# A change to a kernel

A Trainium2 kernel in Tile. Each change is traced through the code before it is run; then its result is given, and at the end why.

## The inputs

From the reference program:

~~~python
D_MODEL = 1024
BATCH = 1
SEQ = 1024
DEPTH = 1
M_HEADS = 4
M_QK = 128
M_V = 256
M_CHUNK = 128
A_HEADS = 8
A_DH = 64
A_DV = 2 * A_DH
Q_BLOCK = 128
ROPE_THETA = 10000.0
D_FF = 2816
CONV_W = 3
EPS = 1e-6
M_QK_W = M_HEADS * M_QK
M_V_W = M_HEADS * M_V
N_GATE = 4 * M_HEADS
A_QK_W = A_HEADS * 2 * A_DH
A_V_W = A_HEADS * A_DV
SPLITS = (M_QK_W, M_QK_W, M_V_W, M_V_W, N_GATE, A_QK_W, A_QK_W, A_V_W, D_MODEL, D_MODEL)
D_IN = sum(SPLITS)
kernel_name = "hybrid_mlstm_diffattn_convffn_encoder"
_first_inputs = setup_inputs
_narrow_inputs = setup_inputs
~~~

The reference program's inputs, by name, type and shape:

~~~text
x: float32 [1, 1024, 1024]
norm1: float32 [1, 1024]
w_in: float32 [1, 1024, 8208]
gate_bias: float32 [1, 16]
m_out_norm: float32 [1, 1024]
q_norm: float32 [1, 64]
k_norm: float32 [1, 64]
lam_q1: float32 [1, 64]
lam_k1: float32 [1, 64]
lam_q2: float32 [1, 64]
lam_k2: float32 [1, 64]
a_out_norm: float32 [1, 128]
p_a: float32 [1, 1024, 1024]
p_b: float32 [1, 1024, 1024]
w_o: float32 [1, 1024, 1024]
norm2: float32 [1, 1024]
w_up: float32 [1, 1024, 5632]
conv_w: float32 [1, 3, 1, 5632]
conv_b: float32 [1, 5632]
w_down: float32 [1, 2816, 1024]
~~~

## The kernel

This version passes the check below. Parts that the changes do not touch are left out, as marked.

~~~python
from contextlib import ExitStack
import numpy as np
import concourse.bass as bass
import concourse.tile as tile
from concourse import mybir
from concourse.masks import make_identity
from concourse._compat import with_exitstack
F32 = mybir.dt.float32
F32R = mybir.dt.float32r
AF = mybir.ActivationFunctionType
ALU = mybir.AluOpType
AX = mybir.AxisListType
PSUM = bass.MemoryType.PSUM
DRAM = bass.MemoryType.DRAM
P = 128
S = 1024
D = 1024
KT = D // P
NB = S // P
MH, MQK, MV = 4, 128, 256
AH, DH, DV = 8, 64, 128
DFF = 2816
NFF = DFF // P
EPS = 1e-6
LAM_INIT = 0.2
O_MQ, O_MK, O_MV, O_MO, O_MG = 0, 512, 1024, 2048, 3072
O_AQ, O_AK, O_AV, O_GA, O_GB = 3088, 4112, 5136, 6160, 7184
NEG = -1.0e30
def bc(ap, shape):
    return ap.broadcast_to(shape)
class Kern:
    def __init__(self, nc, tc, ctx, I):
        self.nc, self.tc, self.I = nc, tc, I
        self.wp = ctx.enter_context(tc.tile_pool(name="wp", bufs=1))
        self.cp = ctx.enter_context(tc.tile_pool(name="cp", bufs=1))
        self.dr = ctx.enter_context(tc.tile_pool(name="dr", bufs=1, space=DRAM))
        self.n = 0
    def nm(self, s):
        self.n += 1
        return f"{s}_{self.n}"
    def psum(self, ctx, small):
        self.pp = ctx.enter_context(self.tc.tile_pool(name=self.nm("pp"), bufs=1, space=PSUM))
        self.sm = small
    def big(self, dt=F32):
        return self.pp.tile([P, 1024], dt, tag="big", bufs=2, name=self.nm("big"))
    def small(self, dt=F32, tag="sm"):
        return self.pp.tile([P, 512], dt, tag=tag, bufs=self.sm[tag], name=self.nm(tag))
    def split(self, hi, lo, src, lo_eng=None):
        self.nc.scalar.copy(hi, src)
        (lo_eng or self.nc.vector).tensor_tensor(lo, src, hi.bitcast(F32), op=ALU.subtract)
    def wgran(self, loads, lo_eng=None):
        nc = self.nc
        raw = self.wp.tile([P, 1024], F32, tag="wraw", bufs=2, name=self.nm("wraw"))
        for view, src in loads:
            nc.sync.dma_start(view(raw), src)
        hi = self.wp.tile([P, 1024], F32R, tag="whi", bufs=3, name=self.nm("whi"))
        lo = self.wp.tile([P, 1024], F32R, tag="wlo", bufs=3, name=self.nm("wlo"))
        self.split(hi, lo, raw, lo_eng)
        return hi, lo
    def load_w(self, srcs, lo_eng=None):
        gr = []
        for g in range(2):
            loads, off = [], 0
            for s in srcs:
                n = s.shape[-1]
                loads.append((
                    lambda r, o=off, n=n: r.rearrange("p (k c) -> p k c", k=4)[:, :, o:o + n],
                    s[g * 512:(g + 1) * 512].rearrange("(k p) c -> p k c", p=P)))
                off += n
            hi, lo = self.wgran(loads, lo_eng)
            gr.append((hi.rearrange("p (k c) -> p k c", k=4), lo.rearrange("p (k c) -> p k c", k=4)))
        return lambda k: (gr[k // 4][0][:, k % 4], gr[k // 4][1][:, k % 4])
    def mm3(self, ps, a, b, start, stop):
        mm = self.nc.tensor.matmul
        mm(ps, a[0], b[0], start=start, stop=False)
        mm(ps, a[0], b[1], start=False, stop=False)
        mm(ps, a[1], b[0], start=False, stop=stop)
    def proj_cm(self, ps, w, c0, x, half):
        for _ in self.proj_cm_g(ps, w, c0, x, half):
            pass
    def proj_cm_g(self, ps, w, c0, x, half):
        t = slice(half * 512, half * 512 + 512)
        for k in range(KT):
            wh, wl = w(k)
            self.mm3(ps, (wh[:, c0:c0 + P], wl[:, c0:c0 + P]),
                     (x[0][k][:, t], x[1][k][:, t]), k == 0, k == KT - 1)
            if k % 2 == 1:
                yield
    def proj_tm(self, ps, w, x, blk):
        for _ in self.proj_tm_g(ps, w, x, blk):
            pass
    def proj_tm_g(self, ps, w, x, blk):
        t = slice(blk * P, blk * P + P)
        for k in range(KT):
            self.mm3(ps, (x[0][k][:, t], x[1][k][:, t]), w(k), k == 0, k == KT - 1)
            if k % 4 == 3:
                yield
def rstd_pow(K, out, ss, n, scr, width):
    K.nc.vector.tensor_scalar(scr, ss, 1.0 / n, EPS, op0=ALU.mult, op1=ALU.add)
    K.nc.gpsimd.tensor_tensor(out, scr, K.mhalf[:scr.shape[0], :width], op=ALU.pow)
def norm_transpose(K, xb, xT, gain, tmp, g4):
    nc = K.nc
    for half in range(2):
        xs = []
        for b4 in range(4):
            blk = half * 4 + b4
            x = xb(blk)
            ss = tmp.tile([P, 2], F32, tag="nss", bufs=4, name=K.nm("nss"))
            o = g4("nxs")
            nc.scalar.activation(o, x, AF.Square, accum_out=ss[:, 0:1])
            r = tmp.tile([P, 1], F32, tag="nr", bufs=4, name=K.nm("nr"))
            rstd_pow(K, r, ss[:, 0:1], D, ss[:, 1:2], 1)
            nc.vector.tensor_scalar(o, x, r, None, op0=ALU.mult)
            xs.append(o)
        for k in range(KT):
            ps = K.small()
            for b4 in range(4):
                nc.tensor.transpose(ps[:, b4 * P:(b4 + 1) * P], xs[b4][:, k * P:(k + 1) * P], K.ident)
            t = slice(half * 512, half * 512 + 512)
            nc.scalar.activation(xT[0][k][:, t], ps, AF.Copy, scale=gain[:, k:k + 1])
            nc.vector.scalar_tensor_tensor(xT[1][k][:, t], ps, gain[:, k:k + 1],
                                           xT[0][k][:, t].bitcast(F32), op0=ALU.mult, op1=ALU.subtract)
def mlstm(K, xn, gate_bias, ha_d):
    nc, tc, I = K.nc, K.tc, K.I
    w_in = I["w_in"][0]
    V, G, A, T = nc.vector, nc.gpsimd, nc.scalar, nc.tensor
    R = 36
    with tc.tile_pool(name="ml", bufs=1) as mp, ExitStack() as es:
        K.psum(es, {"sm": 4})
        def row(tag="rA", bufs=None):
            return mp.tile([R, 1024], F32, tag="r4", bufs=9, name=K.nm("row"))
        def c8(name):
            return mp.tile([R, 8], F32, tag=name, name=name)
        mom = K.cp.tile([P, 8], F32, tag="mom", name="mom")
        nc.sync.dma_start(mom, I["m_out_norm"][0].rearrange("(k p) -> p k", p=P))
        V.tensor_scalar(mom, mom, 0.5, None, op0=ALU.mult)
        graw = mp.tile([P, 8, 16], F32, tag="graw", name="graw")
        nc.sync.dma_start(graw, w_in[:, O_MG:O_MG + 16].rearrange("(k p) c -> p k c", p=P))
        gwh = K.wp.tile([P, 8, P], F32R, tag="whi", bufs=3, name="gwh")
        gwl = K.wp.tile([P, 8, P], F32R, tag="wlo", bufs=3, name="gwl")
        G.memset(gwh.bitcast(F32), 0.0)
        G.memset(gwl.bitcast(F32), 0.0)
        rb = mp.tile([R, 2], F32, tag="rb", name="rb")
        V.memset(rb, 0.0)
        for j, (src, dst) in enumerate(((0, 0), (8, 32), (4, 64), (12, 96))):
            A.copy(gwh[:, :, dst:dst + 4], graw[:, :, src:src + 4])
            V.tensor_tensor(gwl[:, :, dst:dst + 4], graw[:, :, src:src + 4],
                            gwh[:, :, dst:dst + 4].bitcast(F32), op=ALU.subtract)
            p0 = dst % 64
            nc.sync.dma_start(rb[p0:p0 + 4, j // 2:j // 2 + 1],
                              gate_bias[src:src + 4].rearrange("(p o) -> p o", o=1))
        gi, gf = row(), row()
        for half in range(2):
            ps = K.small()
            K.proj_cm(ps, lambda k: (gwh[:, k], gwl[:, k]), 0, xn, half)
            t = slice(half * 512, half * 512 + 512)
            A.activation(gi[:, t], ps[0:R], AF.Identity, bias=rb[:, 0:1])
            A.activation(gf[:, t], ps[64:64 + R], AF.Identity, bias=rb[:, 1:2])
        def ch(r):
            return r.rearrange("p (c l) -> p c l", l=P)
        FW, BW = slice(0, 4), slice(32, 36)
        rst, rneg = row(), row()
# ... lines 163 to 169 left out
        A.activation(e, e, AF.Exp, scale=-1.0)
        A.activation(e, e, AF.Ln, bias=1.0)
# ... lines 172 to 176 left out
        for t_ in (g, me, mn, mpv):
            G.memset(t_, 0.0)
        def scan(dst, a_, b_, rows, n, rev, op0, op1, init):
            s = slice(n - 1, None, -1) if rev else slice(0, n)
            V.tensor_tensor_scan(dst[rows, s], a_[rows, s], b_[rows, s], init, op0=op0, op1=op1)
# ... lines 182 to 199 left out
        def b8(t_):
            return bc(t_.rearrange("p (c o) -> p c o", o=1), [R, 8, P])
        nu = M
        V.tensor_tensor(ch(nu), ch(M), b8(mpv), op=ALU.max)
        u_d = K.dr.tile([R, 1024], F32, tag="u_d", name="u_d")
        iw_d = K.dr.tile([R, 1024], F32, tag="iw_d", name="iw_d")
        a1_d = K.dr.tile([R, 8], F32, tag="a1_d", name="a1_d")
# ... lines 207 to 213 left out
        V.tensor_tensor(e2, b, nu, op=ALU.add)
        A.activation(e2, e2, AF.Exp, scale=-1.0)
        V.tensor_tensor(ch(e1), ch(c), b8(gm), op=ALU.add)
        A.activation(e1, e1, AF.Exp)
        cols = []
        for nme, r_ in (("cT", c), ("e1T", e1), ("e2T", e2)):
            ps = K.small()
            for j in range(8):
                T.transpose(ps[:, j * R:(j + 1) * R], r_[:, j * P:(j + 1) * P], K.ident[:R, :R])
            t_ = mp.tile([P, 8, R], F32, tag=nme, name=nme)
            A.copy(t_.rearrange("p c r -> p (c r)"), ps[:, :8 * R])
            cols.append(t_)
        cT, e1T, e2T = cols
        a1b = mp.tile([P, 2, 32], F32, tag="a1b", name="a1b")
        for d in range(2):
            src = a1_d[32 * d:32 * d + 4, :].rearrange("r c -> (r c)").rearrange("(o n) -> o n", o=1)
            G.dma_start(a1b[:, d, :], bc(src, [P, 32]))
        def project(h):
            wqk = K.load_w([w_in[:, O_MQ + h * 128:O_MQ + h * 128 + 128], w_in[:, O_MK + h * 128:O_MK + h * 128 + 128]])
            qT = mp.tile([P, 1024], F32, tag="qT", bufs=2, name=K.nm("qT"))
            kT = mp.tile([P, 1024], F32, tag="kT", bufs=1, name=K.nm("kT"))
            for dst, c0, sc in ((qT, 0, 1.0), (kT, 128, MQK ** -0.5)):
                for half in range(2):
                    ps = K.small()
                    K.proj_cm(ps, wqk, c0, xn, half)
                    A.activation(dst[:, half * 512:half * 512 + 512], ps, AF.Copy, scale=sc)
            kt = mp.tile([P, 8, P], F32, tag="kt", bufs=2, name=K.nm("kt"))
            for half in range(2):
                ps = K.small()
                for j in range(4):
                    c_ = half * 4 + j
                    T.transpose(ps[:, j * P:(j + 1) * P], kT[:, c_ * P:(c_ + 1) * P], K.ident)
                A.copy(kt[:, half * 4:half * 4 + 4, :].rearrange("p c d -> p (c d)"), ps)
            wv = K.load_w([w_in[:, O_MV + h * MV:O_MV + (h + 1) * MV]])
            va = mp.tile([P, 8, MV + 1], F32, tag="va", bufs=2, name=K.nm("va"))
            G.memset(va[:, :, MV:MV + 1], 1.0)
            for bp in range(4):
                ps = K.small()
                for j in range(2):
                    K.proj_tm(ps[:, j * MV:(j + 1) * MV], wv, xn, bp * 2 + j)
                A.copy(va[:, bp * 2:bp * 2 + 2, 0:MV], ps.rearrange("p (j v) -> p j v", j=2))
            return qT, kT, kt, va
        def ogate(h):
            wo = K.load_w([w_in[:, O_MO + h * MV:O_MO + (h + 1) * MV]])
            t1 = mp.tile([P, 2, 1024], F32, tag="t1", bufs=1, name=K.nm("t1"))
            for cb in range(2):
                for half in range(2):
                    ps = K.small()
                    K.proj_cm(ps, wo, cb * P, xn, half)
                    A.activation(t1[:, cb, half * 512:half * 512 + 512], ps, AF.Tanh, scale=0.5)
            return t1
        def core(h, qT, kT, kt, va):
            st = K.big()
            for j in range(8):
                t = slice(j * P, (j + 1) * P)
                T.matmul(st[:, t], kT[:, t], qT[:, t], start=True, stop=True)
            dirs = []
            for d in range(2):
                rr = 32 * d + h
                pm = mp.tile([P, 1024], F32, tag="r4", bufs=9, name=K.nm("pm"))
# ... lines 274 to 281 left out
                qs = mp.tile([P, 1024], F32, tag="r4", bufs=9, name=K.nm("qs"))
                G.dma_start(qs, bc(iw_d[rr:rr + 1, :], [P, 1024]))
                G.tensor_tensor(qs, qT, qs, op=ALU.mult)
                kw = mp.tile([P, 8, P], F32, tag="r4", bufs=9, name=K.nm("kw"))
                V.tensor_tensor(kw, kt, bc(e1T[:, :, rr:rr + 1], [P, 8, P]), op=ALU.mult)
                dirs.append([pm, qs, kw, None])
            hs = mp.tile([P, 8, MV], F32, tag="hs", bufs=1, name=K.nm("hs"))
            for i in range(8):
                for d in range(2):
                    rr = 32 * d + h
                    pm, qs, kw, C = dirs[d]
                    j = i if d == 0 else 7 - i
                    t = slice(j * P, (j + 1) * P)
                    nps = K.small()
                    T.matmul(nps[:, :MV + 1], pm[:, t], va[:, j, :], start=True, stop=i == 0)
                    if i > 0:
                        T.matmul(nps[:, :MV + 1], qs[:, t], C, start=False, stop=True)
                    if i < 7:
                        kv = K.small()
                        T.matmul(kv[:, :MV + 1], kw[:, j, :], va[:, j, :], start=True, stop=True)
                        Cn = mp.tile([P, MV + 1], F32, tag="C", bufs=4, name=K.nm("C"))
                        if i == 0:
                            V.tensor_copy(Cn, kv[:, :MV + 1])
                        else:
                            V.scalar_tensor_tensor(Cn, C, a1b[:, d, h * 8 + j:h * 8 + j + 1], kv[:, :MV + 1],
                                                   op0=ALU.mult, op1=ALU.add)
                        dirs[d][3] = Cn
                    dn = mp.tile([P, 2], F32, tag="dn", bufs=4, name=K.nm("dn"))
# ... lines 310 to 317 left out
            ss = mp.tile([P, 16], F32, tag="mss", bufs=2, name=K.nm("mss"))
            junk = mp.tile([P, MV], F32, tag="mjunk", bufs=1, name=K.nm("mjunk"))
            for j in range(8):
                A.activation(junk, hs[:, j, :], AF.Square, accum_out=ss[:, j:j + 1])
            r8 = mp.tile([P, 8], F32, tag="mr8", bufs=2, name=K.nm("mr8"))
            rstd_pow(K, r8, ss[:, 0:8], MV, ss[:, 8:16], 8)
            for j in range(8):
                V.tensor_scalar(hs[:, j, :], hs[:, j, :], r8[:, j:j + 1], None, op0=ALU.mult)
            return hs
        def finish(h, hs, t1):
            for cb in range(2):
                for half in range(2):
                    t = slice(half * 512, half * 512 + 512)
                    ps = K.small()
                    for j in range(4):
                        T.transpose(ps[:, j * P:(j + 1) * P], hs[:, half * 4 + j, cb * P:(cb + 1) * P], K.ident)
                    V.tensor_scalar(t1[:, cb, t], t1[:, cb, t], 1.0, mom[:, 2 * h + cb:2 * h + cb + 1],
                                    op0=ALU.add, op1=ALU.mult)
                    V.tensor_tensor(t1[:, cb, t], t1[:, cb, t], ps, op=ALU.mult)
                nc.sync.dma_start(ha_d[(2 * h + cb) * P:(2 * h + cb + 1) * P, :], t1[:, cb, :])
        cur = project(0)
        for h in range(MH):
            hs = core(h, *cur)
            t1 = ogate(h)
            if h + 1 < MH:
                cur = project(h + 1)
            finish(h, hs, t1)
def attention(K, xn, hb_d, sig_d):
    nc, tc, I = K.nc, K.tc, K.I
    w_in = I["w_in"][0]
    V, G, A, T = nc.vector, nc.gpsimd, nc.scalar, nc.tensor
    with tc.tile_pool(name="at", bufs=1) as ap, ExitStack() as es:
        K.psum(es, {"pj": 1, "po": 1, "pt": 2})
        aon = ap.tile([P, 1], F32, tag="aon", name="aon")
        nc.sync.dma_start(aon, I["a_out_norm"][0].rearrange("(p o) -> p o", o=1))
        V.tensor_scalar(aon, aon, 1.0 - LAM_INIT, None, op0=ALU.mult)
        lq = ap.tile([P, 4, DH], F32, tag="gq", name="lq")
        for j, nme in enumerate(("lam_q1", "lam_k1", "lam_q2", "lam_k2")):
            nc.sync.dma_start(lq[:, j, :], bc(I[nme], [P, DH]))
        lam = ap.tile([P, 4], F32, tag="lam", name="lam")
# ... lines 358 to 363 left out
        cos = ap.tile([P, 8, 32], F32, tag="cos", name="cos")
        sin = ap.tile([P, 8, 2, 32], F32, tag="sin", name="sin")
        nc.sync.dma_start(cos, I["rope_cos"].rearrange("(b p) f -> p b f", p=P))
        nc.sync.dma_start(sin, I["rope_sin"].rearrange("(b p) (h f) -> p b h f", p=P, h=2))
        gq = ap.tile([P, 2, 2, DH], F32, tag="gq", name="gq")
        for c_ in range(2):
            nc.sync.dma_start(gq[:, 0, c_, :], bc(I["q_norm"], [P, DH]))
            nc.sync.dma_start(gq[:, 1, c_, :], bc(I["k_norm"], [P, DH]))
        V.tensor_scalar(gq[:, 0], gq[:, 0], DH ** -0.5, None, op0=ALU.mult)
        class Obj:
            pass
        def load_v(hp):
            o = Obj()
            o.w = K.load_w([w_in[:, O_AV + hp * 256:O_AV + hp * 256 + 256]], G)
            o.v = [(ap.tile([P, 8, DV], F32R, tag="vh", bufs=3, name=K.nm("vh")),
                    ap.tile([P, 8, DV], F32R, tag="vl", bufs=3, name=K.nm("vl"))) for _ in range(2)]
            return o
        def v_piece(o, bp):
            ps = K.small(tag="pj")
            for j in range(2):
                yield from K.proj_tm_g(ps[:, j * 256:(j + 1) * 256], o.w, xn, bp * 2 + j)
            p3 = ps.rearrange("p (j v) -> p j v", j=2)
            for hh in range(2):
                t = slice(bp * 2, bp * 2 + 2)
                K.split(o.v[hh][0][:, t, :], o.v[hh][1][:, t, :], p3[:, :, hh * DV:(hh + 1) * DV])
        def load_qk(h):
            o = Obj()
            o.w = K.load_w([w_in[:, O_AQ + h * 128:O_AQ + h * 128 + 128], w_in[:, O_AK + h * 128:O_AK + h * 128 + 128]], G)
            o.q, o.k, o.st = [], [], {}
            return o
        def qk_piece(o, bp):
            ps = K.small(tag="pj")
            for j in range(2):
                yield from K.proj_tm_g(ps[:, j * 256:(j + 1) * 256], o.w, xn, bp * 2 + j)
            raw = ap.tile([P, 512], F32, tag="raw", bufs=2, name=K.nm("raw"))
            A.copy(raw, ps)
            sq = ap.tile([P, 512], F32, tag="sq", bufs=1, name=K.nm("sq"))
            A.activation(sq, raw, AF.Square)
            G.tensor_tensor(raw.rearrange("p (b c) -> p b c", b=2), raw.rearrange("p (b c) -> p b c", b=2),
                            bc(gq.rearrange("p t c d -> p (t c d)").rearrange("p (o c) -> p o c", o=1), [P, 2, 256]),
                            op=ALU.mult)
            ss = ap.tile([P, 24], F32, tag="qss", bufs=2, name=K.nm("qss"))
            V.tensor_reduce(ss[:, 0:8], sq.rearrange("p (c d) -> p c d", d=DH), op=ALU.add, axis=AX.X)
            rstd_pow(K, ss[:, 16:24], ss[:, 0:8], DH, ss[:, 8:16], 8)
            r3 = raw.rearrange("p (c d) -> p c d", d=DH)
            V.tensor_tensor(r3, r3, bc(ss[:, 16:24].rearrange("p (c o) -> p c o", o=1), [P, 8, DH]), op=ALU.mult)
            m1 = ap.tile([P, 512], F32, tag="m1", bufs=1, name=K.nm("m1"))
            m2 = sq
            def v4(t_):
                return t_.rearrange("p (b g f) -> p b g f", b=2, g=8)
            def v5(t_):
                return t_.rearrange("p (b g h f) -> p b g h f", b=2, g=4, h=2)
            cb_ = cos[:, bp * 2:bp * 2 + 2].rearrange("p b (o f) -> p b o f", o=1)
            V.tensor_tensor(v4(m1), v4(raw), bc(cb_, [P, 2, 8, 32]), op=ALU.mult)
            for j in range(2):
                sb_ = sin[:, bp * 2 + j:bp * 2 + j + 1]
                G.tensor_tensor(v5(m2)[:, j], v5(raw)[:, j, :, ::-1, :], bc(sb_, [P, 4, 2, 32]), op=ALU.mult)
            V.tensor_tensor(m1, m1, m2, op=ALU.add)
            st = ap.tile([P, 2, 5, P], F32R, tag="st", bufs=2, name=K.nm("st"))
            x5 = m1.rearrange("p (b t c d) -> p b t c d", b=2, t=2, c=2)
            sg = st.rearrange("p b s (o d) -> p b (s o) d", d=DH)
            A.copy(sg[:, :, 0:4:3, :], x5[:, :, 0])
            V.tensor_tensor(sg[:, :, 1:3, :], x5[:, :, 0], sg[:, :, 0:4:3, :].bitcast(F32), op=ALU.subtract)
            for j in range(2):
                A.copy(sg[:, j, 4:8, :].rearrange("p (c o) d -> p c o d", o=2),
                       bc(x5[:, j, 1].rearrange("p c (o d) -> p c o d", o=1), [P, 2, 2, DH]))
            V.tensor_tensor(sg[:, :, 8:10, :], x5[:, :, 1], sg[:, :, 4:8:2, :].bitcast(F32), op=ALU.subtract)
            o.st[bp] = st
        def qk_turn(o, bp):
            st = o.st[bp]
            q_ = ap.tile([P, 2, 256], F32R, tag="qst", bufs=5, name=K.nm("qst"))
            if bp % 2 == 0:
                o.k.append(ap.tile([P, 3, 512], F32R, tag="kst", bufs=3, name=K.nm("kst")))
            ko = slice((bp % 2) * 256, (bp % 2) * 256 + 256)
            for s0, dst in ((0, q_[:, :, :]), (2, o.k[-1][:, 0:2, ko]), (4, o.k[-1][:, 2:3, ko])):
                n = 2 if s0 < 4 else 1
                pt = K.small(F32R, tag="pt")
                for s_ in range(n):
                    for j in range(2):
                        T.transpose(pt[:, s_ * 256 + j * P:s_ * 256 + (j + 1) * P], st[:, j, s0 + s_, :], K.identr)
                A.copy(dst, pt[:, :n * 256].rearrange("p (s t) -> p s t", s=n))
            o.q.append(q_)
        def soft(o, st, j):
            t = slice(j * P, (j + 1) * P)
            if j == 0:
                st.inv = ap.tile([P, 8], F32, tag="inv", bufs=3, name=K.nm("inv"))
            sm = ap.tile([P, 8], F32, tag="smx", bufs=3, name=K.nm("smx"))
            pt = []
            for c_ in range(2):
                sp = K.big()
                hr = slice(c_ * DH, c_ * DH + DH)
                for half in range(2):
                    out = sp[:, half * 512:half * 512 + 512]
                    T.matmul(out, o.q[st.qp][:, c_, t], o.k[half][:, c_, :], start=True, stop=False)
                    T.matmul(out, o.q[st.qp][hr, c_, t], o.k[half][hr, 2, :], start=False, stop=True)
                V.tensor_reduce(sm[:, c_:c_ + 1], sp, op=ALU.max, axis=AX.X, negate=True)
                p_ = ap.tile([P, 1024], F32, tag=f"p{c_}", bufs=3 - 2 * c_, name=K.nm("p"))
                A.activation(p_, sp, AF.Exp, bias=sm[:, c_:c_ + 1], accum_out=sm[:, 2 + c_:3 + c_])
                pt.append(p_)
            V.reciprocal(sm[:, 4:6], sm[:, 2:4])
            V.tensor_copy(st.inv[:, j:j + 1], sm[:, 4:5])
            V.scalar_tensor_tensor(sm[:, 6:7], sm[:, 5:6], lam[:, 2:3], sm[:, 2:3], op0=ALU.mult, op1=ALU.mult)
            V.scalar_tensor_tensor(pt[0], pt[1], sm[:, 6:7], pt[0], op0=ALU.mult, op1=ALU.add)
            st.w.append(pt[0])
        def step(h, qp):
            st = Obj()
            st.h, st.qp, st.w = h, qp, []
            st.inv = None
            return st
        po_t = K.small(tag="po")
        def av(st, hook):
# ... lines 475 to 478 left out
            def turn(kp):
                pt = K.small(tag="pt")
                for kk in range(2):
                    for j in range(2):
                        kb = kp * 2 + kk
                        T.transpose(pt[:, kk * 256 + j * P:kk * 256 + (j + 1) * P], st.w[j][:, kb * P:(kb + 1) * P], K.ident)
                wh = ap.tile([P, 512], F32R, tag="wTh", bufs=3, name=K.nm("wTh"))
                wl = ap.tile([P, 512], F32R, tag="wTl", bufs=3, name=K.nm("wTl"))
                K.split(wh, wl, pt)
                wT.append((wh, wl))
# ... lines 489 to 501 left out
            st.og = ap.tile([P, 256], F32, tag="og", bufs=2, name=K.nm("og"))
            st.osq = ap.tile([P, 256], F32, tag="osq", bufs=1, name=K.nm("osq"))
# ... lines 504 to 506 left out
        def tail1(st):
            po, inv = st.po, st.inv
            for j in range(2):
                T.matmul(po[:, j:j + 1], st.osq[:, j * P:(j + 1) * P], K.ones[:, 0:1], start=True, stop=True)
            V.tensor_tensor(inv[:, 2:4], inv[:, 0:2], inv[:, 0:2], op=ALU.mult)
            V.tensor_tensor(inv[:, 4:6], po[:, 0:2], inv[:, 2:4], op=ALU.mult)
            rstd_pow(K, inv[:, 2:4], inv[:, 4:6], DV, inv[:, 6:8], 2)
            V.tensor_tensor(inv[:, 2:4], inv[:, 2:4], inv[:, 0:2], op=ALU.mult)
            st.dg = []
            for j in range(2):
                dg = ap.tile([P, P], F32, tag="dg", bufs=2, name=K.nm("dg"))
                V.tensor_scalar(dg, K.ident, inv[:, 2 + j:3 + j], None, op0=ALU.mult)
                st.dg.append(dg)
        def tail2(st):
            po = st.po
            for j in range(2):
                T.matmul(po[:, j * P:(j + 1) * P], K.ones, st.dg[j], start=True, stop=True)
            V.tensor_tensor(st.og, st.og, po, op=ALU.mult)
            nc.sync.dma_start(hb_d[st.h * DV:(st.h + 1) * DV, st.qp * 256:st.qp * 256 + 256], st.og)
        gst = {}
        def gate_w(gg):
            if gg not in gst:
                off = (O_GA, O_GB)[gg // 4] + (gg % 4) * 256
                gst[gg] = K.load_w([w_in[:, off:off + 256]], G)
        def gate_piece(n):
            m, half = (n // 2) % 8, n % 2
            gidx = n // 16
            gate_w(n // 4)
            if n >= 16 and n % 4 == 2 and n < 28:
                gate_w(n // 4 + 1)
            ps = K.small(tag="pj")
            yield from K.proj_cm_g(ps, gst[n // 4], (m % 2) * P, xn, half)
            tg = ap.tile([P, 512], F32, tag="tg", bufs=1, name=K.nm("tg"))
            A.activation(tg, ps, AF.Tanh, scale=0.5)
            nc.sync.dma_start(sig_d[gidx][m * P:(m + 1) * P, half * 512:half * 512 + 512], tg)
        print("free", tile.free_sbuf_bytes_per_partition(tc))
        def run(g):
            for _ in g:
                pass
        def both(g1, g2):
            live = [g1, g2]
            while live:
                for g in list(live):
                    if next(g, live) is live:
                        live.remove(g)
        on = vn = None
        ng = 0
        def gates_n(n):
            nonlocal ng
            for _ in range(n):
                if ng < 32:
                    ng += 1
                    yield from gate_piece(ng - 1)
        def is_v(h):
            return h % 2 == 1 and h + 1 < AH
        def filler(h, n):
            nonlocal on, vn
            if n == 1 and h + 1 < AH:
                on = load_qk(h + 1)
            if n == 5 and h + 1 < AH:
                if is_v(h + 1):
                    vn = load_v((h + 2) // 2)
                else:
                    gate_w(ng // 4)
            if 2 <= n < 6:
                if h + 1 == AH:
                    yield from gates_n(2)
                else:
                    yield from qk_piece(on, n - 2)
                return
            hv, m = (h, n + 2) if n < 2 else (h + 1, n - 6)
            if is_v(hv):
                yield from v_piece(vn, m)
            else:
                yield from gates_n(2 if hv >= AH - 1 else 1)
        o = load_qk(0)
        for bp in range(4):
            run(qk_piece(o, bp))
            if bp:
                qk_turn(o, bp - 1)
        vo = load_v(0)
        run(v_piece(vo, 0))
        qk_turn(o, 3)
        steps = [step(i // 4, i % 4) for i in range(AH * 4)]
        soft(o, steps[0], 0)
        for bp in range(1, 4):
            run(v_piece(vo, bp))
        gate_w(0)
        run(gates_n(2))
        soft(o, steps[0], 1)
        for i in range(AH * 4):
            h, qp = i // 4, i % 4
            cur = steps[i]
            nxt = steps[i + 1] if i + 1 < len(steps) else None
            cur.v = vo.v[h % 2]
            if qp < 3:
                soft(o, nxt, 0)
# ... lines 604 to 612 left out
            else:
# ... lines 614 to 620 left out
                run(filler(h, 7))
                if on is not None:
                    soft(on, nxt, 1)
            if qp == 3:
                o, on = on, None
                if h % 2 == 1:
                    vo = vn
        tail2(steps[-1])
        run(gates_n(32))
        print("free at", tile.free_sbuf_bytes_per_partition(tc))
def merge_ffn(K, ha_d, hb_d, sig_d, out):
    nc, tc, I = K.nc, K.tc, K.I
    V, G, A, T = nc.vector, nc.gpsimd, nc.scalar, nc.tensor
    with tc.tile_pool(name="mf", bufs=1) as fp, ExitStack() as es:
        K.psum(es, {"sm": 4})
        def g4(name, dt=F32):
            return fp.tile([P, 1024], dt, tag="g4", bufs=43, name=K.nm(name))
        def h2(name):
            return [g4(name + "h", F32R) for _ in range(KT)], [g4(name + "l", F32R) for _ in range(KT)]
        def load_h(src, name):
            h = h2(name)
            for k in range(KT):
                raw = g4("hraw")
                nc.sync.dma_start(raw, src[k * P:(k + 1) * P, :])
                K.split(h[0][k], h[1][k], raw)
            return h
        ya = [None] * KT
        y = None
        for gidx, (src, pname) in enumerate(((ha_d, "p_a"), (hb_d, "p_b"))):
# ... lines 650 to 676 left out
        for half in range(2):
# ... lines 678 to 686 left out
        g2 = fp.tile([P, KT], F32, tag="g2", name="g2")
        nc.sync.dma_start(g2, I["norm2"][0].rearrange("(k p) -> p k", p=P))
        xn = h2("xn2")
        norm_transpose(K, lambda blk: acc[blk], xn, g2, fp, g4)
        ffn(K, fp, g4, acc, xn, out)
def ffn(K, fp, g4, acc, xn, out):
    nc, tc, I = K.nc, K.tc, K.I
    V, G, A, T = nc.vector, nc.gpsimd, nc.scalar, nc.tensor
    w_up, w_dn = I["w_up"][0], I["w_down"][0]
    cw = fp.tile([P, 3, 44], F32, tag="cw", name="cw")
    cb = fp.tile([P, 44], F32, tag="cb", name="cb")
    for t in range(3):
        nc.sync.dma_start(cw[:, t, :], I["conv_w"][0][t, 0].rearrange("(k p) -> p k", p=P))
    nc.sync.dma_start(cb, I["conv_b"][0].rearrange("(k p) -> p k", p=P))
    def conv(j, w, c0):
        u = K.big()
        for half in range(2):
            K.proj_cm(u[:, half * 512:half * 512 + 512], w, c0, xn, half)
        c = g4("cv")
        A.activation(c, u, AF.Identity, bias=cb[:, j:j + 1], scale=cw[:, 1, j:j + 1])
        V.scalar_tensor_tensor(c[:, 1:], u[:, :1023], cw[:, 0, j:j + 1], c[:, 1:], op0=ALU.mult, op1=ALU.add)
        V.scalar_tensor_tensor(c[:, :1023], u[:, 1:], cw[:, 2, j:j + 1], c[:, :1023], op0=ALU.mult, op1=ALU.add)
        return c
    def up(j):
        w = K.load_w([w_up[:, j * P:(j + 1) * P], w_up[:, DFF + j * P:DFF + (j + 1) * P]])
        g = conv(NFF + j, w, P)
        A.activation(g, g, AF.Gelu_apprx_tanh)
        a = conv(j, w, 0)
        V.tensor_tensor(a, a, g, op=ALU.mult)
        hh = g4("fhh", F32R)
        hl = g4("fhl", F32R)
        K.split(hh, hl, a)
        return hh, hl
# ... lines 720 to 740 left out
def encoder_block(ctx, tc, I, out):
    nc = tc.nc
    K = Kern(nc, tc, ctx, I)
    K.ident = K.cp.tile([P, P], F32, tag="ident", name="ident")
    make_identity(nc, K.ident)
    K.identr = K.cp.tile([P, P], F32R, tag="identr", name="identr")
    nc.scalar.copy(K.identr, K.ident)
    K.ones = K.cp.tile([P, P], F32, tag="ones", name="ones")
    nc.vector.memset(K.ones, 1.0)
    K.mhalf = K.cp.tile([P, 8], F32, tag="mhalf", name="mhalf")
    nc.vector.memset(K.mhalf, -0.5)
    g1 = K.cp.tile([P, KT], F32, tag="g1", name="g1")
    nc.sync.dma_start(g1, I["norm1"][0].rearrange("(k p) -> p k", p=P))
    ha_d = K.dr.tile([D, S], F32, tag="ha_d", name="ha_d")
    hb_d = K.dr.tile([D, S], F32, tag="hb_d", name="hb_d")
    sig_d = [K.dr.tile([D, S], F32, tag=f"sig{i}", name=f"sig{i}") for i in range(2)]
    xv = I["x"][0]
    stop = I.get("_stop")
    with tc.tile_pool(name="xp", bufs=1) as xp:
        xn = [[xp.tile([P, 1024], F32R, tag=f"xn{i}_{k}", name=f"xn{i}_{k}") for k in range(KT)] for i in range(2)]
        with tc.tile_pool(name="p0", bufs=1) as p0, ExitStack() as es:
            K.psum(es, {"sm": 4})
            def load_x(blk):
                t = p0.tile([P, 1024], F32, tag="x", bufs=4, name=K.nm("x"))
                nc.sync.dma_start(t, xv[blk * P:(blk + 1) * P, :])
                return t
            norm_transpose(K, load_x, xn, g1, p0, lambda n: p0.tile([P, 1024], F32, tag="nxs", bufs=4, name=K.nm(n)))
        mlstm(K, xn, I["gate_bias"][0], ha_d)
        if stop == "mlstm":
            nc.sync.dma_start(out, ha_d)
            return
        attention(K, xn, hb_d, sig_d)
        if stop == "attn":
            nc.sync.dma_start(out, hb_d)
            return
    merge_ffn(K, ha_d, hb_d, sig_d, out)
_INS = ["x", "norm1", "w_in", "gate_bias", "m_out_norm", "q_norm", "k_norm", "lam_q1", "lam_k1", "lam_q2",
        "lam_k2", "a_out_norm", "p_a", "p_b", "w_o", "norm2", "w_up", "conv_w", "conv_b", "w_down"]
def rope_const():
    pos = np.arange(S, dtype=np.float32)
    inv = np.float32(10000.0) ** (-np.arange(0, DH, 2, dtype=np.float32) / np.float32(DH))
    ang = pos[:, None] * inv[None, :].astype(np.float32)
    cos, sin = np.cos(ang).astype(np.float32), np.sin(ang).astype(np.float32)
    return cos, np.ascontiguousarray(np.concatenate([-sin, sin], axis=1))
def kernel(**inputs):
# ... lines 786 to 788 left out
    arrays, I = {}, {}
    data = {n: np.ascontiguousarray(inputs[n]) for n in _INS}
    data["rope_cos"], data["rope_sin"] = rope_const()
    for name, a in data.items():
        arrays[f"in_{name}_dram"] = a
        I[name] = nc.dram_tensor(f"in_{name}_dram", a.shape, mybir.dt.from_np(a.dtype), kind="ExternalInput").ap()
    out = nc.dram_tensor("out_dram", (1, S, D), F32, kind="ExternalOutput").ap()
# ... lines 796 to 800 left out
~~~

## The check

Each version is built for the chip and then run in the instruction-level simulator with its race detector on. The run must end, and the outputs must be finite and agree with the reference within bounds. A version can fail by a data race, a semaphore race, a deadlock, NaN or inf, wrong values, a read of memory that it has not written, or a refusal by the build. The simulator fills memory that was never written with NaN and refuses most reads of bytes that still belong to an earlier tile. Tile gives a tile its slot at its first write; tiles of one tag take their slots in the order in which the code first writes them, while other ready work may be reordered; a deadlock over slots is found when the kernel is built.

## Change 1, to the kernel above

~~~diff
--- before.py
+++ after.py
@@ -26,6 +26,7 @@
 O_MQ, O_MK, O_MV, O_MO, O_MG = 0, 512, 1024, 2048, 3072
 O_AQ, O_AK, O_AV, O_GA, O_GB = 3088, 4112, 5136, 6160, 7184
 NEG = -1.0e30
+MG = 4
 def bc(ap, shape):
     return ap.broadcast_to(shape)
 class Kern:
@@ -35,14 +36,16 @@
         self.cp = ctx.enter_context(tc.tile_pool(name="cp", bufs=1))
         self.dr = ctx.enter_context(tc.tile_pool(name="dr", bufs=1, space=DRAM))
         self.n = 0
+        self.gst, self.ng = {}, 0
     def nm(self, s):
         self.n += 1
         return f"{s}_{self.n}"
-    def psum(self, ctx, small):
+    def psum(self, ctx, small, nbig=2):
+        self.nbig = nbig
         self.pp = ctx.enter_context(self.tc.tile_pool(name=self.nm("pp"), bufs=1, space=PSUM))
         self.sm = small
     def big(self, dt=F32):
-        return self.pp.tile([P, 1024], dt, tag="big", bufs=2, name=self.nm("big"))
+        return self.pp.tile([P, 1024], dt, tag="big", bufs=self.nbig, name=self.nm("big"))
     def small(self, dt=F32, tag="sm"):
         return self.pp.tile([P, 512], dt, tag=tag, bufs=self.sm[tag], name=self.nm(tag))
     def split(self, hi, lo, src, lo_eng=None):
@@ -95,6 +98,25 @@
             self.mm3(ps, (x[0][k][:, t], x[1][k][:, t]), w(k), k == 0, k == KT - 1)
             if k % 4 == 3:
                 yield
+    def gate_w(self, gg):
+        if gg not in self.gst and gg < 8:
+            off = (O_GA, O_GB)[gg // 4] + (gg % 4) * 256
+            self.gst[gg] = self.load_w([self.I["w_in"][0][:, off:off + 256]], self.nc.gpsimd)
+    def gates(self, count, pool, ahead=False):
+        for _ in range(count):
+            n = self.ng
+            if n >= 32:
+                return
+            self.ng += 1
+            m, half, gidx = (n // 2) % 8, n % 2, n // 16
+            self.gate_w(n // 4)
+            if ahead and n % 4 == 2:
+                self.gate_w(n // 4 + 1)
+            ps = self.small(tag="pj")
+            yield from self.proj_cm_g(ps, self.gst[n // 4], (m % 2) * P, self.xn, half)
+            tg = pool.tile([P, 512], F32, tag="tg", bufs=1, name=self.nm("tg"))
+            self.nc.scalar.activation(tg, ps, AF.Tanh, scale=0.5)
+            self.nc.sync.dma_start(self.sig_d[gidx][m * P:(m + 1) * P, half * 512:half * 512 + 512], tg)
 def rstd_pow(K, out, ss, n, scr, width):
     K.nc.vector.tensor_scalar(scr, ss, 1.0 / n, EPS, op0=ALU.mult, op1=ALU.add)
     K.nc.gpsimd.tensor_tensor(out, scr, K.mhalf[:scr.shape[0], :width], op=ALU.pow)
@@ -105,10 +127,10 @@
         for b4 in range(4):
             blk = half * 4 + b4
             x = xb(blk)
-            ss = tmp.tile([P, 2], F32, tag="nss", bufs=4, name=K.nm("nss"))
+            ss = tmp.tile([P, 2], F32, tag="nss", bufs=8, name=K.nm("nss"))
             o = g4("nxs")
             nc.scalar.activation(o, x, AF.Square, accum_out=ss[:, 0:1])
-            r = tmp.tile([P, 1], F32, tag="nr", bufs=4, name=K.nm("nr"))
+            r = tmp.tile([P, 1], F32, tag="nr", bufs=8, name=K.nm("nr"))
             rstd_pow(K, r, ss[:, 0:1], D, ss[:, 1:2], 1)
             nc.vector.tensor_scalar(o, x, r, None, op0=ALU.mult)
             xs.append(o)
@@ -126,7 +148,7 @@
     V, G, A, T = nc.vector, nc.gpsimd, nc.scalar, nc.tensor
     R = 36
     with tc.tile_pool(name="ml", bufs=1) as mp, ExitStack() as es:
-        K.psum(es, {"sm": 4})
+        K.psum(es, {"pj": 2, "cr": 4}, 1)
         def row(tag="rA", bufs=None):
             return mp.tile([R, 1024], F32, tag="r4", bufs=9, name=K.nm("row"))
         def c8(name):
@@ -134,6 +156,32 @@
         mom = K.cp.tile([P, 8], F32, tag="mom", name="mom")
         nc.sync.dma_start(mom, I["m_out_norm"][0].rearrange("(k p) -> p k", p=P))
         V.tensor_scalar(mom, mom, 0.5, None, op0=ALU.mult)
+        def project(h):
+            wqk = K.load_w([w_in[:, O_MQ + h * 128:O_MQ + h * 128 + 128], w_in[:, O_MK + h * 128:O_MK + h * 128 + 128]])
+            qT = mp.tile([P, 1024], F32, tag="qT", bufs=2, name=K.nm("qT"))
+            kT = mp.tile([P, 1024], F32, tag="kT", bufs=1, name=K.nm("kT"))
+            for dst, c0, sc in ((qT, 0, 1.0), (kT, 128, MQK ** -0.5)):
+                for half in range(2):
+                    ps = K.small(tag="pj")
+                    K.proj_cm(ps, wqk, c0, xn, half)
+                    A.activation(dst[:, half * 512:half * 512 + 512], ps, AF.Copy, scale=sc)
+            kt = mp.tile([P, 8, P], F32, tag="kt", bufs=2, name=K.nm("kt"))
+            for half in range(2):
+                ps = K.small(tag="cr")
+                for j in range(4):
+                    c_ = half * 4 + j
+                    T.transpose(ps[:, j * P:(j + 1) * P], kT[:, c_ * P:(c_ + 1) * P], K.ident)
+                A.copy(kt[:, half * 4:half * 4 + 4, :].rearrange("p c d -> p (c d)"), ps)
+            wv = K.load_w([w_in[:, O_MV + h * MV:O_MV + (h + 1) * MV]])
+            va = mp.tile([P, 8, MV + 1], F32, tag="va", bufs=2, name=K.nm("va"))
+            G.memset(va[:, :, MV:MV + 1], 1.0)
+            for bp in range(4):
+                ps = K.small(tag="pj")
+                for j in range(2):
+                    K.proj_tm(ps[:, j * MV:(j + 1) * MV], wv, xn, bp * 2 + j)
+                A.copy(va[:, bp * 2:bp * 2 + 2, 0:MV], ps.rearrange("p (j v) -> p j v", j=2))
+            return qT, kT, kt, va
+        cur = project(0)
         graw = mp.tile([P, 8, 16], F32, tag="graw", name="graw")
         nc.sync.dma_start(graw, w_in[:, O_MG:O_MG + 16].rearrange("(k p) c -> p k c", p=P))
         gwh = K.wp.tile([P, 8, P], F32R, tag="whi", bufs=3, name="gwh")
@@ -151,7 +199,7 @@
                               gate_bias[src:src + 4].rearrange("(p o) -> p o", o=1))
         gi, gf = row(), row()
         for half in range(2):
-            ps = K.small()
+            ps = K.small(tag="pj")
             K.proj_cm(ps, lambda k: (gwh[:, k], gwl[:, k]), 0, xn, half)
             t = slice(half * 512, half * 512 + 512)
             A.activation(gi[:, t], ps[0:R], AF.Identity, bias=rb[:, 0:1])
@@ -217,7 +265,7 @@
         A.activation(e1, e1, AF.Exp)
         cols = []
         for nme, r_ in (("cT", c), ("e1T", e1), ("e2T", e2)):
-            ps = K.small()
+            ps = K.small(tag="cr")
             for j in range(8):
                 T.transpose(ps[:, j * R:(j + 1) * R], r_[:, j * P:(j + 1) * P], K.ident[:R, :R])
             t_ = mp.tile([P, 8, R], F32, tag=nme, name=nme)
@@ -228,37 +276,12 @@
         for d in range(2):
             src = a1_d[32 * d:32 * d + 4, :].rearrange("r c -> (r c)").rearrange("(o n) -> o n", o=1)
             G.dma_start(a1b[:, d, :], bc(src, [P, 32]))
-        def project(h):
-            wqk = K.load_w([w_in[:, O_MQ + h * 128:O_MQ + h * 128 + 128], w_in[:, O_MK + h * 128:O_MK + h * 128 + 128]])
-            qT = mp.tile([P, 1024], F32, tag="qT", bufs=2, name=K.nm("qT"))
-            kT = mp.tile([P, 1024], F32, tag="kT", bufs=1, name=K.nm("kT"))
-            for dst, c0, sc in ((qT, 0, 1.0), (kT, 128, MQK ** -0.5)):
-                for half in range(2):
-                    ps = K.small()
-                    K.proj_cm(ps, wqk, c0, xn, half)
-                    A.activation(dst[:, half * 512:half * 512 + 512], ps, AF.Copy, scale=sc)
-            kt = mp.tile([P, 8, P], F32, tag="kt", bufs=2, name=K.nm("kt"))
-            for half in range(2):
-                ps = K.small()
-                for j in range(4):
-                    c_ = half * 4 + j
-                    T.transpose(ps[:, j * P:(j + 1) * P], kT[:, c_ * P:(c_ + 1) * P], K.ident)
-                A.copy(kt[:, half * 4:half * 4 + 4, :].rearrange("p c d -> p (c d)"), ps)
-            wv = K.load_w([w_in[:, O_MV + h * MV:O_MV + (h + 1) * MV]])
-            va = mp.tile([P, 8, MV + 1], F32, tag="va", bufs=2, name=K.nm("va"))
-            G.memset(va[:, :, MV:MV + 1], 1.0)
-            for bp in range(4):
-                ps = K.small()
-                for j in range(2):
-                    K.proj_tm(ps[:, j * MV:(j + 1) * MV], wv, xn, bp * 2 + j)
-                A.copy(va[:, bp * 2:bp * 2 + 2, 0:MV], ps.rearrange("p (j v) -> p j v", j=2))
-            return qT, kT, kt, va
         def ogate(h):
             wo = K.load_w([w_in[:, O_MO + h * MV:O_MO + (h + 1) * MV]])
             t1 = mp.tile([P, 2, 1024], F32, tag="t1", bufs=1, name=K.nm("t1"))
             for cb in range(2):
                 for half in range(2):
-                    ps = K.small()
+                    ps = K.small(tag="pj")
                     K.proj_cm(ps, wo, cb * P, xn, half)
                     A.activation(t1[:, cb, half * 512:half * 512 + 512], ps, AF.Tanh, scale=0.5)
             return t1
@@ -292,12 +315,12 @@
                     pm, qs, kw, C = dirs[d]
                     j = i if d == 0 else 7 - i
                     t = slice(j * P, (j + 1) * P)
-                    nps = K.small()
+                    nps = K.small(tag="cr")
                     T.matmul(nps[:, :MV + 1], pm[:, t], va[:, j, :], start=True, stop=i == 0)
                     if i > 0:
                         T.matmul(nps[:, :MV + 1], qs[:, t], C, start=False, stop=True)
                     if i < 7:
-                        kv = K.small()
+                        kv = K.small(tag="cr")
                         T.matmul(kv[:, :MV + 1], kw[:, j, :], va[:, j, :], start=True, stop=True)
                         Cn = mp.tile([P, MV + 1], F32, tag="C", bufs=4, name=K.nm("C"))
                         if i == 0:
@@ -328,21 +351,23 @@
             for cb in range(2):
                 for half in range(2):
                     t = slice(half * 512, half * 512 + 512)
-                    ps = K.small()
+                    ps = K.small(tag="cr")
                     for j in range(4):
                         T.transpose(ps[:, j * P:(j + 1) * P], hs[:, half * 4 + j, cb * P:(cb + 1) * P], K.ident)
                     V.tensor_scalar(t1[:, cb, t], t1[:, cb, t], 1.0, mom[:, 2 * h + cb:2 * h + cb + 1],
                                     op0=ALU.add, op1=ALU.mult)
                     V.tensor_tensor(t1[:, cb, t], t1[:, cb, t], ps, op=ALU.mult)
                 nc.sync.dma_start(ha_d[(2 * h + cb) * P:(2 * h + cb + 1) * P, :], t1[:, cb, :])
-        cur = project(0)
         for h in range(MH):
             hs = core(h, *cur)
             t1 = ogate(h)
             if h + 1 < MH:
                 cur = project(h + 1)
+            else:
+                for _ in K.gates(MG, mp):
+                    pass
             finish(h, hs, t1)
-def attention(K, xn, hb_d, sig_d):
+def attention(K, xn, hb_d):
     nc, tc, I = K.nc, K.tc, K.I
     w_in = I["w_in"][0]
     V, G, A, T = nc.vector, nc.gpsimd, nc.scalar, nc.tensor
@@ -372,6 +397,19 @@
         V.tensor_scalar(gq[:, 0], gq[:, 0], DH ** -0.5, None, op0=ALU.mult)
         class Obj:
             pass
+        pend = []
+        QD, TD = 3, 2
+        def later(n, f):
+            pend.append([n, f])
+        def tick():
+            for p in list(pend):
+                p[0] -= 1
+                if p[0] <= 0:
+                    pend.remove(p)
+                    p[1]()
+        def flush():
+            while pend:
+                tick()
         def load_v(hp):
             o = Obj()
             o.w = K.load_w([w_in[:, O_AV + hp * 256:O_AV + hp * 256 + 256]], G)
@@ -405,6 +443,8 @@
             ss = ap.tile([P, 24], F32, tag="qss", bufs=2, name=K.nm("qss"))
             V.tensor_reduce(ss[:, 0:8], sq.rearrange("p (c d) -> p c d", d=DH), op=ALU.add, axis=AX.X)
             rstd_pow(K, ss[:, 16:24], ss[:, 0:8], DH, ss[:, 8:16], 8)
+            later(QD, lambda: qk_rope(o, bp, raw, sq, ss))
+        def qk_rope(o, bp, raw, sq, ss):
             r3 = raw.rearrange("p (c d) -> p c d", d=DH)
             V.tensor_tensor(r3, r3, bc(ss[:, 16:24].rearrange("p (c o) -> p c o", o=1), [P, 8, DH]), op=ALU.mult)
             m1 = ap.tile([P, 512], F32, tag="m1", bufs=1, name=K.nm("m1"))
@@ -430,6 +470,8 @@
             V.tensor_tensor(sg[:, :, 8:10, :], x5[:, :, 1], sg[:, :, 4:8:2, :].bitcast(F32), op=ALU.subtract)
             o.st[bp] = st
         def qk_turn(o, bp):
+            if bp not in o.st:
+                flush()
             st = o.st[bp]
             q_ = ap.tile([P, 2, 256], F32R, tag="qst", bufs=5, name=K.nm("qst"))
             if bp % 2 == 0:
@@ -511,6 +553,9 @@
             V.tensor_tensor(inv[:, 2:4], inv[:, 0:2], inv[:, 0:2], op=ALU.mult)
             V.tensor_tensor(inv[:, 4:6], po[:, 0:2], inv[:, 2:4], op=ALU.mult)
             rstd_pow(K, inv[:, 2:4], inv[:, 4:6], DV, inv[:, 6:8], 2)
+            later(TD, lambda: tail1b(st))
+        def tail1b(st):
+            inv = st.inv
             V.tensor_tensor(inv[:, 2:4], inv[:, 2:4], inv[:, 0:2], op=ALU.mult)
             st.dg = []
             for j in range(2):
@@ -518,45 +563,25 @@
                 V.tensor_scalar(dg, K.ident, inv[:, 2 + j:3 + j], None, op0=ALU.mult)
                 st.dg.append(dg)
         def tail2(st):
+            if not hasattr(st, "dg"):
+                flush()
             po = st.po
             for j in range(2):
                 T.matmul(po[:, j * P:(j + 1) * P], K.ones, st.dg[j], start=True, stop=True)
             V.tensor_tensor(st.og, st.og, po, op=ALU.mult)
             nc.sync.dma_start(hb_d[st.h * DV:(st.h + 1) * DV, st.qp * 256:st.qp * 256 + 256], st.og)
-        gst = {}
-        def gate_w(gg):
-            if gg not in gst:
-                off = (O_GA, O_GB)[gg // 4] + (gg % 4) * 256
-                gst[gg] = K.load_w([w_in[:, off:off + 256]], G)
-        def gate_piece(n):
-            m, half = (n // 2) % 8, n % 2
-            gidx = n // 16
-            gate_w(n // 4)
-            if n >= 16 and n % 4 == 2 and n < 28:
-                gate_w(n // 4 + 1)
-            ps = K.small(tag="pj")
-            yield from K.proj_cm_g(ps, gst[n // 4], (m % 2) * P, xn, half)
-            tg = ap.tile([P, 512], F32, tag="tg", bufs=1, name=K.nm("tg"))
-            A.activation(tg, ps, AF.Tanh, scale=0.5)
-            nc.sync.dma_start(sig_d[gidx][m * P:(m + 1) * P, half * 512:half * 512 + 512], tg)
-        print("free", tile.free_sbuf_bytes_per_partition(tc))
         def run(g):
             for _ in g:
-                pass
+                tick()
         def both(g1, g2):
             live = [g1, g2]
             while live:
                 for g in list(live):
                     if next(g, live) is live:
                         live.remove(g)
+                    elif g is g2:
+                        tick()
         on = vn = None
-        ng = 0
-        def gates_n(n):
-            nonlocal ng
-            for _ in range(n):
-                if ng < 32:
-                    ng += 1
-                    yield from gate_piece(ng - 1)
         def is_v(h):
             return h % 2 == 1 and h + 1 < AH
         def filler(h, n):
@@ -567,10 +592,10 @@
                 if is_v(h + 1):
                     vn = load_v((h + 2) // 2)
                 else:
-                    gate_w(ng // 4)
+                    K.gate_w(K.ng // 4)
             if 2 <= n < 6:
                 if h + 1 == AH:
-                    yield from gates_n(2)
+                    yield from K.gates(3, ap, True)
                 else:
                     yield from qk_piece(on, n - 2)
                 return
@@ -578,7 +603,7 @@
             if is_v(hv):
                 yield from v_piece(vn, m)
             else:
-                yield from gates_n(2 if hv >= AH - 1 else 1)
+                yield from K.gates(3 if hv >= AH - 1 else 1, ap, hv >= AH - 1)
         o = load_qk(0)
         for bp in range(4):
             run(qk_piece(o, bp))
@@ -591,8 +616,7 @@
         soft(o, steps[0], 0)
         for bp in range(1, 4):
             run(v_piece(vo, bp))
-        gate_w(0)
-        run(gates_n(2))
+        run(K.gates(2, ap))
         soft(o, steps[0], 1)
         for i in range(AH * 4):
             h, qp = i // 4, i % 4
@@ -626,7 +650,7 @@
                 if h % 2 == 1:
                     vo = vn
         tail2(steps[-1])
-        run(gates_n(32))
+        run(K.gates(32, ap, True))
         print("free at", tile.free_sbuf_bytes_per_partition(tc))
 def merge_ffn(K, ha_d, hb_d, sig_d, out):
     nc, tc, I = K.nc, K.tc, K.I
@@ -757,19 +781,20 @@
     xv = I["x"][0]
     stop = I.get("_stop")
     with tc.tile_pool(name="xp", bufs=1) as xp:
-        xn = [[xp.tile([P, 1024], F32R, tag=f"xn{i}_{k}", name=f"xn{i}_{k}") for k in range(KT)] for i in range(2)]
+        K.sig_d = sig_d
+        K.xn = xn = [[xp.tile([P, 1024], F32R, tag=f"xn{i}_{k}", name=f"xn{i}_{k}") for k in range(KT)] for i in range(2)]
         with tc.tile_pool(name="p0", bufs=1) as p0, ExitStack() as es:
             K.psum(es, {"sm": 4})
             def load_x(blk):
-                t = p0.tile([P, 1024], F32, tag="x", bufs=4, name=K.nm("x"))
+                t = p0.tile([P, 1024], F32, tag="x", bufs=8, name=K.nm("x"))
                 nc.sync.dma_start(t, xv[blk * P:(blk + 1) * P, :])
                 return t
-            norm_transpose(K, load_x, xn, g1, p0, lambda n: p0.tile([P, 1024], F32, tag="nxs", bufs=4, name=K.nm(n)))
+            norm_transpose(K, load_x, xn, g1, p0, lambda n: p0.tile([P, 1024], F32, tag="nxs", bufs=8, name=K.nm(n)))
         mlstm(K, xn, I["gate_bias"][0], ha_d)
         if stop == "mlstm":
             nc.sync.dma_start(out, ha_d)
             return
-        attention(K, xn, hb_d, sig_d)
+        attention(K, xn, hb_d)
         if stop == "attn":
             nc.sync.dma_start(out, hb_d)
             return
~~~

### Trace

1. Hunks in order.
   - `MG = 4`. `Kern` gains `gst`, `ng` and `nbig`, and `big()` takes `bufs=self.nbig`.
   - `gate_w` and `gates` become methods that use PSUM tag `pj`, the `whi`/`wlo`/`wraw` tags and `tg`.
   - `norm_transpose`: `nss` and `nr` go from 4 to 8 slots.
   - `mlstm`: PSUM becomes `{"pj": 2, "cr": 4}` with one `big`. `project` and `project(0)` move before the gate preactivations. All shown `K.small()` calls get a tag. The last head runs `K.gates(MG, mp)` before `finish`.
   - `attention`: a `pend` queue. The rope half of `qk_piece` and the second half of `tail1` are deferred, and `qk_turn` and `tail2` may flush. `run` and `both` tick. Gate counts go from 2 to 3.
   - `encoder_block`: `K.sig_d` and `K.xn` are set; `x` and `nxs` get 8 slots.

2. PSUM banks. A `big` is 4 KiB, so two banks. `mlstm`: 1x2 + 2 + 4 = 8. `attention` keeps `nbig=2`: 4 + 1 + 1 + 2 = 8. `p0` has only `sm`. `merge_ffn` has 4 + 4 = 8. Each `K.psum` call resets `nbig` to its argument or to 2. All fit the 8 banks of 2 KiB.

3. Does one `big` slot block `core`? `st` is written by 8 matmuls and read while `pm` is made for d=0,1 (lines left out). The next head's `st` comes after those reads in the code, and no read of the old `st` depends on the new one. It only waits.

4. Names and moved reads. `project` uses `w_in`, `xn`, `mp`, `G`, `A`, `T` and `K.ident`, all defined before it. It reads no gate row and no `a1b`. `K.xn` and `K.sig_d` are set before `mlstm(...)` runs. `gates` is called with `mp` in `mlstm` and `ap` in `attention`, and both PSUM sets hold `pj`. A left-out `mlstm` line calling `K.small()` without a tag would raise a KeyError. Those lines sit in the scan and row arithmetic and in `core`; none is visible as such a call.

5. Weight slots at the start of `mlstm` (3 per tag). The order is wqk g0, wqk g1, wv g0, wv g1, gwh. wv g1 waits for wqk g0, freed by the last `kT` projection. gwh waits for wqk g1, freed by the same projection. Those projections need only `pj`, `xn`, `qT` and `kT`. The gate rows then take `r4`, which `project` does not touch. No cycle.

6. `cr` and `pj` order. `cr`: kt(0), three column transposes, core(0), kt(1), finish(0), core(1) and so on. kt(1) needs `kT`(1), whose single slot waits on core(0)'s `st` matmuls and kt(0). finish(0) needs `t1` and `hs`, already made. ogate(1) needs `t1`, freed by finish(0)'s store. Every wait points backward in the code. For head 3, `pj` has ogate(3) and then gates 0..3, whose `tg` (1 slot) is freed by its DMA. `finish` is independent of these gates.

7. Gate numbering and group lifetime, the likely place for a slot deadlock.
   - `mlstm` does n=0..3 (group 0), leaving ng=4.
   - Before the attention loop: `run(K.gates(2, ap))` does n=4,5 and loads group 1.
   - Head 0: n=0,1 do gates 6,7. `load_qk(1)` is emitted before gate 7. Its second granule waits for group 1's first granule, freed by gate 7. Gate 7's `pj` precedes all `qk_piece(on, ·)` `pj` tiles, so it does not wait on that load.
   - Heads 1/2: `K.gate_w(2)`, gates 8..11. Heads 3/4: 12..15. Heads 5/6: group 4, 16..19. So each `load_qk` finds one gate left, the last of its group.

8. The tail. filler(6,5): `K.gate_w(K.ng // 4)` gives group 5. filler(6,6) with 3 does 20,21,22, and at 22%4==2 `gate_w(6)` is issued. Its second granule waits for group 5's first, freed by gate 23, which needs nothing of group 6. filler(6,7): 23,24,25. filler(7,0): 26 (loads group 7),27,28. filler(7,1): 29,30,31; at 30 `gate_w(8)` stops at `gg < 8`. All 32 are done. Later calls return at `n >= 32` with ng still 32. Every `sig_d` half-row is written once: gidx 0 for n<16, 1 for the rest.

9. Can the deferred rope miss its turn? `proj_tm_g` yields at k=3 and 7, so a piece has 4 yields. `later(QD, ...)` with QD=3 fires at the third yield of the next piece, before that piece writes `raw` and `sq`. First trips: piece 0 registers; piece 1's third tick emits rope(0); then `qk_turn(o, 0)` finds `o.st[0]`. At the end, `run(v_piece(vo, 0))` gives 4 ticks, rope(3) is out, and `qk_turn(o, 3)` is served. In the main loop, should `qk_turn` come earlier, `if bp not in o.st: flush()` emits it.

10. Slots in that deferral. `sq` and `m1` have one slot and `raw` and `qss` two. rope(n) is emitted before sq(n+1) is written, so sq(n)'s last access precedes the next tile in the code. `st` has 2 slots: on the first trips st(2) is made during piece 3, after `qk_turn(o, 1)`; only st(2) and then st(3) live. In `both`, ticks come only for `g2`. The lines that pass the generators are left out. If g2 were the AV generator, counts could differ. Then a later sq(n+1) write could be emitted before rope(n), but rope(n) reads nothing of piece n+1, so its instructions can go first.

11. Closures. `lambda: qk_rope(o, bp, raw, sq, ss)` binds one generator call's frame, and `bp` is not rebound there. `lambda: tail1b(st)` binds the call's `st`. `tick` walks `list(pend)` and removes before calling; neither callback appends or flushes. No double run.

12. `tail1b`. It reads `inv[:, 2:4]` written by `rstd_pow` and `inv[:, 0:2]` from `soft`, and nothing between writes them: another step has its own `inv`. `tail2` flushes when `dg` is missing, and `step` does not set `dg`. Is `po` overwritten between? `tail1` has already read `po[:, 0:2]`, and `tail1b` does not touch `po`. `inv` has 3 slots for steps i-1, i and i+1. `tail2` stays where it was, so `tail1b` is emitted no later than that.

13. Accumulation bits. The Trainium skill's PSUM page says a group start clears bits over the whole bank. In `gates` one group covers the 512 columns. In `project`'s V part two groups share a bank, but j=0 ends before j=1 starts. The deferral moves no matmul into an open group on `pj`.

14. SBUF. `p0`: 64 KiB of x and nxs + 64 (xn) + 32 (wp), fine. `mlstm`: cp 1632 + wp 32768 + xp 65536 + mp about 102300 with `tg` is about 202200 of about 212800 bytes. `merge_ffn` is close: g4 176128 + wp 32768 + cp 1632 = 210528. Then cw 544, cb 192, g2 32, nss 256 and nr 256 give 211808, leaving about 1000. The growth is 256 bytes. Part of `merge_ffn` and `down` is left out; a kilobyte of small tiles there would decide it. Printed lines fit.

15. Operand legality. No GpSimd operand moved to PSUM: `gate_w` splits `raw` in SBUF with GpSimd, and rope's GpSimd ops use `raw`, `sin` and `sq`, all SBUF.

16. Weighing. No fault was found on the printed lines. The riskiest new access is the deferred rope's use of single-slot `sq`, closed by the third of four ticks and by `flush()` in `qk_turn`. Next is the tight `merge_ffn` space, then group lifetimes in `whi`, closed in steps 7 and 8. The forecast is a pass, with remaining risk in space or a slot cycle in left-out lines.

Verdict before the run: it passes the check (chance of passing: 82 in 100).

### Result

The version passed the check.

## Why change 1 passed

A near version deadlocked:

~~~text
DeadlockException: Deadlock detected!
Tile whi_545_3676 (needed by I-3678, InstTensorCopy from kernel.py::52) is waiting for a slot of tag 'whi' of pool 'wp' (bufs=3); all of that tag's slots are held by whi_522_3479, whi_525_3485, whi_542_3669.
Tile wraw_586_4007 (needed by I-4008, InstDMACopy from kernel.py::58) is waiting for a slot of tag 'wraw' of pool 'wp' (bufs=2); all of that tag's slots are held by wraw_544_3673, wraw_583_4001.
Tile pj_551_3738 (needed by I-3739, InstMatmult from kernel.py::78) is waiting for a slot of tag 'pj' of pool 'pp_539' (bufs=1); all of that tag's slots are held by pj_547_3680.
[cut]
~~~

From that version to this one:

~~~diff
--- before.py
+++ after.py
@@ -27,5 +27,5 @@
 O_AQ, O_AK, O_AV, O_GA, O_GB = 3088, 4112, 5136, 6160, 7184
 NEG = -1.0e30
-MG = 6
+MG = 4
 def bc(ap, shape):
     return ap.broadcast_to(shape)
@@ -365,5 +365,5 @@
                 cur = project(h + 1)
             else:
-                for _ in K.gates(MG, mp, True):
+                for _ in K.gates(MG, mp):
                     pass
             finish(h, hs, t1)
~~~

The place most easily broken is `load_qk(0)` at the start of attention. `wp` outlives `mlstm`, so a gate group that is loaded but unfinished keeps two of the three `whi` slots. Here `MG = 4` ends exactly with group 0, and `K.gates(MG, mp)` leaves `ahead` False, so `gate_w(1)` is not called at n=2. `load_qk(0)` therefore waits on nothing that comes later.

In the near version, `MG = 6` with `True` loads group 1 at n=2, and gates 6 and 7 are left for `run(K.gates(2, ap))`. The holders whi_522_3479 and whi_525_3485 are likely group 1, and whi_542_3669 the first granule of `load_qk(0)`. The second granule, whi_545_3676, waits for group 1's first, which only gate 7 frees. Gate 7 needs the single `pj` slot after the first `qk_piece` calls, and pj_547_3680 is likely held by the first piece, which lacks that second granule. The wraw wait likely follows from this.

Both edits matter: `MG = 4` with `True` would still leave group 1 resident (not run). The three slots and the single `pj` come from the code. That tiles of a tag are first written in code order comes from the stated checker rules.

On a chip. No chip run of this version is shown, and a pass in the simulator leaves that open.

The trace in hindsight. The forecast was right. Steps 7 and 8 decided it by following gate groups through `whi`, and step 7 has the key fact, "leaving ng=4". It did not follow `load_qk(0)`, where the near version stopped.

Step 7 is false in "each `load_qk` finds one gate left, the last of its group". That holds for `load_qk(1)`, (3), (5) and (7), with gates 7, 11, 15 and 19. `load_qk(0)` finds no unfinished group, and (2), (4) and (6) meet V weights.

Steps 3, 4, 10 and 14 rested partly on left-out lines, and step 10's other `both` order was a guess. The pass settles the space, KeyError and build-time slot doubts.

To carry over. When a phase starts work whose weights sit in a pool that outlives it, list which slots are still held at the phase's end. Check that the next phase's first loads do not wait on a release queued behind their own users, prefetch flags included.
